# A change to a kernel

A Trainium2 kernel in Tile. Each change is traced through the code before it is run; then its result is given, and at the end why.

## The inputs

From the reference program:

~~~python
D_MODEL = 1024
BATCH = 1
SEQ = 256
DEPTH = 2
HEAD_DIM = 64
ATTN_WIDTH = D_MODEL
N_Q_HEADS = ATTN_WIDTH // HEAD_DIM
N_KV_HEADS = N_Q_HEADS // 4
Q_PER_KV = N_Q_HEADS // N_KV_HEADS
KV_WIDTH = N_KV_HEADS * HEAD_DIM
WINDOW = 128
ATTN_BLOCK = 128
D_INNER = D_MODEL
SSM_HEAD_DIM = 64
N_SSM_HEADS = D_INNER // SSM_HEAD_DIM
N_SSM_GROUPS = 2
SSM_HEADS_PER_GROUP = N_SSM_HEADS // N_SSM_GROUPS
D_STATE = 128
CONV_WIDTH = 4
CHUNK = 128
CONV_CH = D_INNER + 2 * N_SSM_GROUPS * D_STATE
MIX_WIDTH = ATTN_WIDTH + D_INNER
IN_SPLITS = tuple(int(s) for s in np.cumsum([ATTN_WIDTH, KV_WIDTH, KV_WIDTH, ATTN_WIDTH, D_INNER, CONV_CH]))
IN_WIDTH = IN_SPLITS[-1] + N_SSM_HEADS
DEEPNORM_ALPHA = (2.0 * DEPTH) ** 0.25
DEEPNORM_BETA = (8.0 * DEPTH) ** -0.25
LN_EPS = 1e-5
RMS_EPS = 1e-5
DEPTH_2 = 1
GRID_W = 64
EPS = 1e-6
D_CONV = 1024
CONV_WIDTH_2 = 3
N_HEADS = 8
N_KV_HEADS_2 = 2
HEAD_DIM_2 = 128
AXIS_DIM = HEAD_DIM_2 // 2
ROPE_THETA = 10000.0
Q_BLOCK = 128
def setup_inputs(seed=0):
    out = dict(first_inputs(seed))
    for name, value in second_inputs(seed + 1).items():
        if name != "x":
            out[name + "_2"] = value
    for name, value in third_inputs(seed + 2).items():
        if name != "x":
            out[name + "_3"] = value
    return out
def setup_inputs(seed=0):
    import zlib
    import numpy as np
    out = dict(_drawn_inputs(seed))
    spreads = {}
    factors = {'conv_b': 3.544,
     'ssm_norm_w': 3.882,
     'sinks': 4.005,
     'q_norm_g_2': 8.0,
     'k_norm_g_2': 8.0,
     'b_ada_3': 7.264,
     'norm_w_3': 7.271,
     'q_lora_norm_w_3': 8.0,
     'kv_lora_norm_w_3': 8.0,
     'w_uq_3': 3.139,
     'qn_nope_a_3': 8.0,
     'qn_rope_a_3': 8.0,
     'kn_nope_a_3': 8.0,
     'kn_rope_a_3': 8.0,
     'qn_b_3': 8.0,
     'kn_b_3': 8.0}
    for name, (base, spread) in spreads.items():
        noise = np.random.default_rng([zlib.crc32(name.encode()), seed]).standard_normal(out[name].shape)
        drawn = base * np.exp(spread * noise) if base else spread * noise
        out[name] = __import__('jax').numpy.asarray(drawn.astype(out[name].dtype))
    for name, factor in factors.items():
        out[name] = (out[name] * factor).astype(out[name].dtype)
    return out
~~~

## The kernel

This version passes the check below. Parts that the changes do not touch are left out, as marked.

~~~python
import math
from contextlib import ExitStack
from itertools import chain, cycle, islice, zip_longest
import numpy as np
import concourse.bass as bass
import concourse.tile as tile
from concourse import mybir
F32 = mybir.dt.float32
F32R = mybir.dt.float32r
I32 = mybir.dt.int32
AF = mybir.ActivationFunctionType
ALU = mybir.AluOpType
AX = mybir.AxisListType.X
PSUM = bass.MemoryType.PSUM
P = 128
T = 256
D = 1024
NT = T // P
NK = D // P
ALPHA = 4.0 ** 0.25
NEG = 1.0e30
GR = 2048
# ... lines 23 to 31 left out
PERM_ROPE = np.concatenate([np.arange(0, 128, 2), np.arange(1, 128, 2)])
class Packer:
    def __init__(self):
        self.parts, self.off, self.kt, self.at = [], {}, {}, 0
    def add(self, name, w, nkt, ncols):
        k, n = w.shape
        self.kt[name] = k // P
        w = w.reshape(k // P, P, n)
        out = []
        for c0 in range(0, n, ncols):
            c1 = min(n, c0 + ncols)
            for k0 in range(0, k // P, nkt):
                k1 = min(k // P, k0 + nkt)
                g = np.ascontiguousarray(w[k0:k1, :, c0:c1].transpose(1, 0, 2)).reshape(-1)
                out.append((self.at, k0, k1 - k0, c0, c1 - c0))
                self.parts.append(g)
                self.at += g.size
        self.off[name] = out
    def array(self):
        return np.concatenate(self.parts)
class Cols:
    def __init__(self):
        self.parts, self.off, self.n = [], {}, 0
    def add(self, name, v):
        v = np.asarray(v)
        a = v.reshape(-1, P).T
        self.off[name] = (self.n, a.shape[1])
        self.parts.append(a)
        self.n += a.shape[1]
    def array(self):
        return np.ascontiguousarray(np.concatenate(self.parts, axis=1))
class Rows:
    def __init__(self):
        self.parts, self.off, self.n = [], {}, 0
    def add(self, name, v):
        v = np.asarray(v).reshape(-1)
        self.off[name] = (self.n, v.size)
        self.parts.append(v)
        self.n += v.size
    def array(self):
        return np.ascontiguousarray(np.concatenate(self.parts or [np.zeros(1, np.float32)]))[None, :]
def consts():
    f = np.float32
    i = np.arange(P)
    c = Cols()
    c.parts.append(np.eye(P, dtype=f)); c.off["ident"] = (c.n, P); c.n += P
    c.parts.append((i[:, None] <= i[None, :]).astype(f)); c.off["U"] = (c.n, P); c.n += P
    c.parts.append((i[:, None] < i[None, :]).astype(f)); c.off["Us"] = (c.n, P); c.n += P
    c.parts.append(np.ones((P, P), f)); c.off["ones"] = (c.n, P); c.n += P
    d0 = (i[:, None] - i[None, :]).astype(f)
    j = np.arange(2 * P)
# ... lines 83 to 89 stand in the diff
    pass
def pack_block1(L, a):
    f = lambda n: np.asarray(a[n])
    w_in, w_out = f("w_in"), f("w_out")
    for l in range(2):
        w = w_in[l]
        q, k, v, za, zs, xbc, dt = np.split(w, np.cumsum([1024, 256, 256, 1024, 1024, 1536]), axis=1)
        L.pk.add(f"q{l}", q[:, PERM_ATTN], 8, 256)
        L.pk.add(f"k{l}", k, 8, 256)
        L.pk.add(f"v{l}", np.concatenate([v, dt], axis=1), 3, 272)
        L.pk.add(f"bc{l}", xbc[:, 1024:], 8, 256)
        L.pk.add(f"xs{l}", xbc[:, :1024], 8, 256)
        L.pk.add(f"za{l}", za[:, PERM_ATTN], 8, 256)
        L.pk.add(f"zs{l}", zs, 8, 256)
        wo = np.concatenate([w_out[l][1024:], w_out[l][:1024][PERM_ATTN]], axis=0)
# ... lines 105 to 113 left out
        L.rows.add(f"dtb{l}", f("dt_bias")[l])
        L.rows.add(f"alog{l}", f("a_log")[l])
        L.rows.add(f"sinks{l}", f("sinks")[l])
    L.big["lngb"] = np.ascontiguousarray(np.stack([f("ln_g"), f("ln_b")], axis=1)).reshape(2, 2 * D)
def pack_block2(L, a):
    f = lambda n: np.asarray(a[n + "_2"])[0]
    w = f("w_in")
    cb, cc, cx, q, k, v, gc, ga = np.split(w, np.cumsum([1024, 1024, 1024, 1024, 256, 256, 1024]), axis=1)
    hp = lambda m: m.reshape(m.shape[0], -1, P)[:, :, PERM_ROPE].reshape(m.shape[0], -1)
    L.pk.add("mq", hp(q), 8, 256)
    L.pk.add("mkv", np.concatenate([hp(k), v], axis=1), 4, 512)
    for i in range(4):
        s = slice(256 * i, 256 * i + 256)
# ... lines 127 to 138 left out
    L.cols.add("qng", f("q_norm_g")[PERM_ROPE])
    L.cols.add("kng", f("k_norm_g")[PERM_ROPE])
    i = np.arange(64)
    rot = np.zeros((P, P), np.float32)
    rot[i + 64, i] = -1.0
    rot[i, i + 64] = 1.0
    t = np.arange(T)
    inv = np.float32(10000.0) ** (-np.arange(0, 64, 2, dtype=np.float32) / np.float32(64))
    ang = np.concatenate([(t // 64).astype(np.float32)[:, None] * inv, (t % 64).astype(np.float32)[:, None] * inv],
                         axis=1).T
    tab = np.concatenate([rot, np.tile(np.cos(ang), (2, 1)), np.tile(np.sin(ang), (2, 1))], axis=1)
    L.big["rope2"] = np.ascontiguousarray(tab.astype(np.float32))
# ... lines 151 to 157 stand in the diff
    wm[:, 16:] = w2.reshape(16, 8, P, GR)
    L.big["wm"] = wm
def pack_block3(L, a):
    f = lambda n: np.asarray(a[n + "_3"])
    w = f("w_in")[0]
    cq, ckv, kr, ga, qb, kb, vb, fb, gb, ma, mb = np.split(
        w, np.cumsum([384, 256, 32, 512, 512, 512, 512, 8, 512, 1024]), axis=1)
    L.pk.add("ada", f("w_ada")[0], 4, 512)
    L.pk.add("kvf", np.concatenate([kr, fb, kb, vb], axis=1), 4, 356)
    L.pk.add("lora", np.concatenate([cq, ckv], axis=1), 8, 256)
    L.pk.add("ga3", ga, 8, 256)
    L.pk.add("qb", qb, 8, 256)
# ... lines 170 to 177 left out
    one = np.ones(64, np.float32)
# ... lines 179 to 186 left out
    L.rows.add("bf", f("b_f")[0])
    L.rows.add("qnr", f("qn_rope_a")[0])
    L.rows.add("knr", f("kn_rope_a")[0])
    L.big["bada"] = np.ascontiguousarray(f("b_ada")[0].reshape(6, 512))
    L.big["posn"] = np.ascontiguousarray(f("positions")[0].reshape(NT, P).T)
    i = np.arange(P)
    j = np.arange(2 * P)
    z = np.float32(0)
    q = np.concatenate([np.where(i[None, :] // 64 <= i[:, None] // 64, z, np.float32(-NEG)),
                        np.where(j[None, :] // 64 <= (i[:, None] + P) // 64, z, np.float32(-NEG)),
                        np.where(i[None, :] <= i[:, None], z, np.float32(NEG)),
                        np.where(j[None, :] <= i[:, None] + P, z, np.float32(NEG))], axis=1)
    L.big["mask3"] = np.ascontiguousarray(q.astype(np.float32))
    sel = np.zeros((P, P), np.float32)
    sel[[0, 1, 32, 64, 96]] = 1.0
# ... lines 202 to 204 left out
    inv = np.float32(10000.0) ** (-np.arange(0, 32, 2, dtype=np.float32) / np.float32(32))
    L.big["ada_c"] = np.ascontiguousarray(np.concatenate([sel, half, np.tile(inv, (P, 1))], axis=1).astype(np.float32))
class Net:
    def __init__(self, tc, L, ap, ctx, tags, raw_bufs=4, half_bufs=3, ahead=2):
        self.tc, self.nc, self.L, self.ap = tc, tc.nc, L, ap
        self.const = ctx.enter_context(tc.tile_pool(name="const", bufs=1))
# ... lines 211 to 213 left out
        self.rings = {n: cycle([f"{n}{i}" for i in range(m)]) for n, m in (("raw", raw_bufs), ("half", half_bufs))}
        self.stream = "n"
# ... lines 216 to 218 left out
        self.moe_stream([], ["raw"])
        nc = self.nc
        n = L.cst.n
        self.cst = self.const.tile([P, n], F32, name="cst")
        self.colt = self.const.tile([P, L.cols.n], F32, name="colt")
        nr = max(1, L.rows.n)
        self.rowt = self.const.tile([P, nr], F32, name="rowt")
        self.ident = self.c("ident")
        self.ones = self.c("ones")
    def consts(self):
# ... lines 229 to 231 left out
        nc.sync.dma_start(self.rowt, ap["rows"].to_broadcast([P, self.rowt.shape[1]]))
    def cut(self, t, shape):
        n = int(np.prod(shape[1:]))
        t = t[:, :n]
        if len(shape) == 3:
            t = t.rearrange("p (a b) -> p a b", a=shape[1])
# ... lines 238 to 240 left out
    def sm(self, shape, name, dt=F32):
        n = int(np.prod(shape[1:]))
        for size, bufs in ((16, 12), (64, 10 if self.stream == "s" else 4), (160, 1)):
            if n <= size:
                return self.cut(self.act.tile([P, size], dt, name=name, tag=f"{self.stream}{size}", bufs=bufs), shape)
        raise ValueError(shape)
    def tl(self, tag, shape, name, dt=F32):
        size, bufs = self.tags[tag]
        return self.cut(self.act.tile([P, size], dt, name=name, tag=tag, bufs=bufs), shape)
    def a8(self, name, tag, dt=F32):
        return self.slot(tag, name, dt)
    def c(self, name):
        o, n = self.L.cst.off[name]
        return self.cst[:, o:o + n]
# ... lines 255 to 262 left out
    def aux(self, name="aux"):
        return self.ps.tile([P, 512], F32, name=name, tag="aux", bufs=3)
    def po(self, name="o"):
        return self.ps.tile([P, 512], F32, name=name, tag="o", bufs=2)
    def slot(self, tag, name, dt=F32):
# ... lines 268 to 270 left out
    def raw(self, off, n):
        t = self.slot("raw", "raw")
        src = bass.AP(tensor=self.ap["wd"].tensor, offset=self.ap["wd"].offset + off, ap=[[n, P], [1, n]])
        self.nc.sync.dma_start(t[:, :n], src)
        return t
    def plan(self, names):
        self.todo = self.halves(names)
        self.order = []
    def halves(self, names):
        nc = self.nc
        for name in names:
            extra = list(self.extra.get(name, ()))
            left = self.count(name)
            for off, k0, nk, c0, ncol in self.L.pk.off[name]:
                t = self.raw(off, nk * ncol)
                step = GR // 2 // ncol
                for s0 in range(0, nk, step):
# ... lines 288 to 292 left out
                    src = t[:, s0 * ncol:s1 * ncol]
# ... lines 294 to 297 left out
    def prepare(self, n):
        for _ in range(n):
            nxt = next(self.todo, None)
            if nxt is not None:
                self.order.append(nxt)
# ... lines 303 to 336 left out
    def dense_t(self, name, x, nkt, evict, head=0, tail=0, done=None, side=iter(())):
        ps = {}
        parts = []
        total = self.count(name)
        for i, part in enumerate(self.weights(name)):
# ... lines 342 to 352 left out
            parts = []
    def rows_part(self, parts, tiles, x, nkt, evict, ps):
        nc = self.nc
        for k0, nk, c0, ncol, wh, wl in parts:
            step = min(512, ncol)
            for kk in range(nk):
                kt = k0 + kk
                xh, xl = x(kt)
                for t in tiles:
                    ts = slice(t * P, t * P + P)
                    for j in range(0, ncol, step):
# ... lines 364 to 369 left out
                        first, last = kt == 0, kt == nkt - 1
                        nc.tensor.matmul(o, xh[:, ts], wh[:, kk, js], start=first, stop=False, skip_group_check=True)
                        nc.tensor.matmul(o, xh[:, ts], wl[:, kk, js], start=False, stop=False, skip_group_check=True)
                        nc.tensor.matmul(o, xl[:, ts], wh[:, kk, js], start=False, stop=last, skip_group_check=True)
                        if last:
# ... lines 375 to 378 left out
    def lag(self, n):
        work, now = [], [0]
        def push(f):
            work.append((now[0] + n, f))
# ... lines 383 to 397 left out
    def rstd(self, v, shape, name):
        V = self.nc.vector
        y = self.sm(shape, name + "y")
        t = self.sm(shape, name + "t")
        V.tensor_scalar(t.bitcast(I32), v.bitcast(I32), 1, None, op0=ALU.logical_shift_right)
        V.tensor_scalar(y.bitcast(I32), t.bitcast(I32), -1.0, float(0x5F3759DF), op0=ALU.mult, op1=ALU.add)
        for _ in range(3):
            V.tensor_tensor(t, y, y, op=ALU.mult)
            V.scalar_tensor_tensor(t, t, -0.5, v, op0=ALU.mult, op1=ALU.mult)
            V.scalar_tensor_tensor(y, t, 1.5, y, op0=ALU.add, op1=ALU.mult)
        return y
    def log1p_exp_neg(self, e, shape, name):
        nc = self.nc
        w = self.sm(shape, name + "w")
        l = self.sm(shape, name + "ln")
        d = self.sm(shape, name + "d")
        r = self.sm(shape, name + "rc")
        nc.vector.tensor_scalar(w, e, 1.0, None, op0=ALU.add)
        nc.scalar.activation(l, w, AF.Ln)
        nc.vector.scalar_tensor_tensor(d, w, -1.0, e, op0=ALU.add, op1=ALU.subtract)
        nc.vector.reciprocal(r, w)
        nc.vector.tensor_tensor(d, d, r, op=ALU.mult)
        nc.vector.tensor_tensor(l, l, d, op=ALU.subtract)
        return l
    def cols_of(self, rows, evict):
        for k in range(0, NK, 4):
            pv = self.aux().rearrange("p (j q) -> p j q", j=4)
            for j in range(4):
                self.nc.tensor.transpose(pv[:, j], rows[:, (k + j) * P:(k + j + 1) * P], self.ident)
            evict(pv, k)
    def x_tile(self, rows, t, x, gain, bias=None):
        nc, V = self.nc, self.nc.vector
        xh, xl = x
        ts = slice(t * P, t * P + P)
        def ev(pv, k):
            y = None if bias is None else self.tl("ev", [P, 4, P], "xy")
            for j in range(4):
                f = k + j
                g = gain[:, f:f + 1]
                if bias is None:
                    nc.scalar.activation(xh[:, f, ts], pv[:, j], AF.Copy, scale=g)
                    V.scalar_tensor_tensor(xl[:, f, ts], pv[:, j], g, xh[:, f, ts].bitcast(F32), op0=ALU.mult,
                                           op1=ALU.subtract)
                else:
                    V.tensor_scalar(y[:, j], pv[:, j], g, bias[:, f:f + 1], op0=ALU.mult, op1=ALU.add)
            if bias is not None:
                self.split(xh[:, k:k + 4, ts], xl[:, k:k + 4, ts], y)
        self.cols_of(rows, ev)
    def new_x(self):
        return self.kt(self.a8("xh", "X", F32R)), self.kt(self.a8("xl", "Y", F32R))
    def rms_tile(self, rows, u):
        nc, V = self.nc, self.nc.vector
# ... lines 450 to 456 stand in the diff
    def silu2(self, dst, src, z):
        self.nc.scalar.activation(src, z, AF.Tanh, scale=0.5)
        self.nc.vector.scalar_tensor_tensor(dst, src, 1.0, z, op0=ALU.add, op1=ALU.mult)
    def layer1(self, l, h, x, pre, nxt):
        nc = self.nc
        V = nc.vector
        col, row = self.col, self.row
        S2 = [P, 2, T]
        xk = lambda kt: (x[0][:, kt], x[1][:, kt])
        vt = self.tl("vt", S2, "vt")
        dtr = self.sm([P, NT, 16], "dtr")
        def ev_v(ps, t, c0, n):
            nc.scalar.activation(vt[:, t], ps[:, 0:256], AF.Copy)
# ... lines 470 to 472 left out
        xsT = self.kt(self.a8("xsT", "A2"))
        bcT = self.tl("bcT", [P, 4, T], "bcT")
        cw, cb = self.cwh
        def conv(ps, f0, dst):
            u = self.tl("ev", [P, 2, T + 3], "cvin")
            V.memset(u[:, :, 0:3], 0.0)
            nc.scalar.activation(u[:, :, 3:], ps, AF.Copy)
            acc = self.tl("ev", S2, "cvacc")
# ... lines 481 to 486 left out
            th = self.tl("ev", S2, "cvth")
            nc.scalar.activation(th, acc, AF.Tanh)
            V.scalar_tensor_tensor(dst, th, 1.0, acc, op0=ALU.add, op1=ALU.mult)
        self.dense_f(f"bc{l}", x, lambda ps, m: conv(ps, 8 + m, bcT[:, m:m + 2]))
        M4 = [self.a8("M", slot).rearrange("p (q c j l) -> p q c j l", q=2, c=NT, j=4) for slot in ("A4", "A5")]
        Cs = self.a8("Cs", "A1").rearrange("p (q j l) -> p q j l", q=4, j=4)
        scan = chain(self.ssd_decays(steps[1], bcT, M4, Cs), self.ssd(l, steps, M4, Cs, xsT, bcT))
        self.dense_f(f"xs{l}", x, lambda ps, m: conv(ps, m, xsT[:, m:m + 2]), scan, 2)
        qT = self.kt(self.a8("qT", "A0"))
        kT = self.tl("kT", S2, "kT")
        self.dense_f(f"k{l}", x, lambda ps, m: nc.scalar.activation(kT, ps, AF.Copy), scan)
        self.dense_f(f"q{l}", x, lambda ps, m: nc.scalar.activation(qT[:, m:m + 2], ps, AF.Copy), scan)
        self.drain(scan)
        oT = self.kt(self.a8("oT", "A1"))
        attn = self.attention1(l, qT, kT, vt, oT)
        zs, za = self.kt(self.a8("zs", "A4")), self.kt(self.a8("za", "A5"))
        sh, sl = self.kt(self.a8("sh", "A3", F32R)), self.kt(self.a8("sl", "A6", F32R))
        self.dense_f(f"zs{l}", x, lambda ps, m: self.silu2(zs[:, m:m + 2], self.tl("ev", S2, "zth"), ps), attn)
# ... lines 505 to 507 left out
        self.dense_f(f"za{l}", x, lambda ps, m: self.silu2(za[:, m:m + 2], self.tl("ev", S2, "zth"), ps), norm)
        self.drain(norm)
        ah, al = self.kt(self.a8("ah", "A0", F32R)), self.kt(self.a8("al", "A4", F32R))
# ... lines 511 to 516 left out
        def done(t):
            self.stream = "n"
            st = self.sm([P, 2, 6], "bnst")
            mv = self.sm([P, 2], "bnmv")
            ve = self.sm([P, 1], "bnve")
            for j in range(2):
                V.bn_stats(st[:, j], h[:, t, j * 512:(j + 1) * 512])
            V.bn_aggr(mv, st)
            V.tensor_scalar(ve, mv[:, 1:2], 1e-5, None, op0=ALU.add)
            rs = self.rstd(ve, [P, 1], "ln")
            V.tensor_scalar(h[:, t], h[:, t], mv[:, 0:1], rs, op0=ALU.subtract, op1=ALU.mult)
            nxt(t)
        pre()
        self.dense_t(f"wo{l}", xo, 16, ev_o, tail=self.half_bufs + len(self.extra.get(f"wo{l}", ())), done=done)
    def attention1(self, l, qT, kT, vt, oT):
        nc, V = self.nc, self.nc.vector
        dist = self.c("dist")
        sink = self.row(f"sinks{l}")
        self.stream = "a"
        sink8 = self.sm([P, 16], "sink8")
        V.tensor_scalar(sink8, sink, 8.0, None, op0=ALU.mult)
        KS = ((0, slice(0, 128)), (1, slice(128, 384)))
        S, inv = {}, {}
        def scores(gp):
            s = S[gp] = [self.tl("s4", [P, 4, 384], "s4") for p in range(2)]
            for i in range(4):
                pp = [self.aux(), self.aux()]
# ... lines 544 to 554 left out
        def softmax(gp):
            s = S[gp]
            inv[gp] = self.sm([P, 2, 4, 2], "inv")
            for p in range(2):
                kv = 2 * gp + p
                self.stream = "a"
                mx = self.sm([P, 4, 2], "mx")
                nb = self.sm([P, 4, 2], "nb")
                es = self.sm([P, 4, 2], "es")
# ... lines 564 to 572 left out
                for i in range(4):
                    for b, ks in KS:
                        nc.scalar.activation(s[p][:, i, ks], s[p][:, i, ks], AF.Exp, bias=nb[:, i, b:b + 1], scale=0.125,
                                             accum_out=sm[:, i, b:b + 1])
# ... lines 577 to 612 left out
        nc, V = self.nc, self.nc.vector
        row = self.row
        self.stream = "s"
# ... lines 616 to 620 left out
        V.scalar_tensor_tensor(dt, dtr, 0.0, lp, op0=ALU.max, op1=ALU.add)
# ... lines 622 to 635 left out
        nc, V = self.nc, self.nc.vector
# ... lines 637 to 664 left out
        nc, V = self.nc, self.nc.vector
# ... lines 666 to 708 left out
    def gated_norm(self, l, g, z2, sh, sl):
        nc, V = self.nc, self.nc.vector
        pr = self.mm("pr")
        prv = pr.rearrange("p (g t) -> p g t", g=2)
        for gg in range(2):
# ... lines 714 to 727 left out
            rs = self.rstd(ve, [P, 2], "gn")
# ... lines 729 to 738 left out
        nc, V = self.nc, self.nc.vector
# ... lines 740 to 771 left out
    def mixer(self, h, x, done):
        nc, V = self.nc, self.nc.vector
# ... lines 774 to 793 left out
        self.stream = "s"
# ... lines 795 to 809 left out
        nc.scalar.activation(k1, pkv, AF.Copy, scale=col("kng"))
# ... lines 811 to 829 left out
        self.stream = "s"
# ... lines 831 to 834 left out
        ah, al = self.kt(self.a8("ah", "A3", F32R)), self.kt(self.a8("al", "A4", F32R))
        side = self.attention2(qT, kT, vt, sc, ah, al)
        ch, cl = self.kt(self.a8("ch", "A5", F32R)), self.kt(self.a8("cl", "A6", F32R))
        for i in range(4):
            m0 = 2 * i
            cc = self.tl("ev", S2, "ccs")
            u = self.tl("ev", [P, 2, T + 2], "cvu")
            acc = self.tl("ev", S2, "cva")
            def ev_cc(ps, m):
                nc.scalar.activation(cc, ps, AF.Copy)
# ... lines 845 to 861 left out
        gc, ga = self.kt(self.a8("gc", "A0")), self.kt(self.a8("ga", "A1"))
        self.dense_f("mgc", x, lambda ps, m: nc.scalar.activation(gc[:, m:m + 2], ps, AF.Tanh, scale=0.5))
        self.dense_f("mga", x, lambda ps, m: nc.scalar.activation(ga[:, m:m + 2], ps, AF.Tanh, scale=0.5))
        mh, ml = self.kt(self.a8("mh", "A2", F32R)), self.kt(self.a8("ml", "X", F32R))
        self.dense_f("mco", (ch, cl), lambda ps, m: V.scalar_tensor_tensor(gc[:, m:m + 2], gc[:, m:m + 2], 1.0, ps,
                                                                           op0=ALU.add, op1=ALU.mult))
        self.fetch(2)
        def ev_ao(ps, m):
            ms = slice(m, m + 2)
            V.scalar_tensor_tensor(ga[:, ms], ga[:, ms], 1.0, ps, op0=ALU.add, op1=ALU.mult)
            V.tensor_tensor(gc[:, ms], gc[:, ms], ga[:, ms], op=ALU.add)
            nc.scalar.activation(mh[:, ms], gc[:, ms], AF.Copy, scale=0.5)
            V.scalar_tensor_tensor(ml[:, ms], gc[:, ms], 0.5, mh[:, ms].bitcast(F32), op0=ALU.mult, op1=ALU.subtract)
        self.dense_f("mao", (ah, al), ev_ao)
        self.fetch(4)
        self.dense_t("mo", lambda kt: (mh[:, kt], ml[:, kt]), NK,
                     lambda ps, t, c0, n: V.tensor_tensor(h[:, t, c0:c0 + n], h[:, t, c0:c0 + n], ps, op=ALU.add),
                     tail=self.half_bufs, done=done)
    def attention2(self, qT, kT, vt, sc, ah, al):
        nc, V = self.nc, self.nc.vector
        for kv in range(2):
            pr = self.a8("pr", ("A1", "A2")[kv]).rearrange("p (h t k) -> p h t k", h=4, t=NT)
            self.stream = "a"
            mx = self.sm([P, 4, 2], "mx")
            sm = self.sm([P, 4, 2], "sm")
            for i in range(4):
                hd = 4 * kv + i
                pv = self.aux().rearrange("p (t k) -> p t k", t=NT)
                for t in range(NT):
                    nc.tensor.matmul(pv[:, t], qT[:, hd, t * P:t * P + P], kT[:, kv], start=True, stop=True)
                V.tensor_reduce(mx[:, i], pv, axis=AX, op=ALU.max)
                V.scalar_tensor_tensor(mx[:, i], mx[:, i], -1.0, sc.rearrange("p (t h) -> p h t", t=NT)[:, hd],
                                       op0=ALU.mult, op1=ALU.mult)
                for t in range(NT):
                    nc.scalar.activation(pr[:, i, t], pv[:, t], AF.Exp, bias=mx[:, i, t:t + 1],
                                         scale=sc[:, 8 * t + hd:8 * t + hd + 1], accum_out=sm[:, i, t:t + 1])
                yield
            V.reciprocal(sm, sm)
# ... lines 900 to 902 left out
            yield
            for t in range(NT):
                o = self.po("o0")
                for b in range(NT):
                    ps = self.aux()
                    for i in range(4):
                        nc.tensor.transpose(ps[:, i * P:(i + 1) * P], pr[:, i, t, b * P:(b + 1) * P], self.ident)
                    pt = self.tl("at", [P, 512], "pt")
                    nc.scalar.activation(pt, ps, AF.Copy)
                    nc.tensor.matmul(o, vt[:, b, kv * P:kv * P + P], pt, start=b == 0, stop=b == 1)
                    yield
                ov = o.rearrange("p (i q) -> p i q", i=4)
# ... lines 915 to 937 stand in the diff
            for j in range(4):
# ... lines 939 to 1007 stand in the diff
        W = self.tl("ev", [P, NT, 4, 32], "W")
        s3 = [P, 4, 32]
        for t in range(NT):
            V.tensor_tensor(S[:, t], self.c("iota")[:, None, :].to_broadcast(s3), pos4[:, t, :, None].to_broadcast(s3),
                            op=ALU.is_equal)
            V.tensor_tensor(W[:, t], S[:, t], w4[:, t, :, None].to_broadcast(s3), op=ALU.mult)
        Sv = S.rearrange("p t e s -> p t (e s)")
        Wv = W.rearrange("p t e s -> p t (e s)")
        xg = self.tl("b4", [P, NK, P], "xg")
        for k in range(0, NK, 4):
            ps = self.aux()
            for j in range(4):
# ... lines 1020 to 1022 left out
            for j in range(4):
                nc.scalar.activation(xg[:, k + j], ps[:, j * P:(j + 1) * P], AF.Copy,
                                     scale=self.col("n2g")[:, k + j:k + j + 1])
        pw = self.aux()
        for t in range(NT):
            nc.tensor.transpose(pw[:, t * P:(t + 1) * P], Wv[:, t], self.ident)
        wt = self.tl("ev", [P, T], "wt")
        V.tensor_copy(wt, pw[:, :T])
        p1, p3 = self.mm("p1"), self.mm("p3")
        for k in range(NK):
            for w, ps in ((0, p1), (1, p3)):
                raw = [x.rearrange("p (e f) -> p e f", e=2) for x in load(2 * k + w)]
                for e in range(4):
                    es = slice(32 * e, 32 * e + 32)
                    nc.tensor.matmul(ps[es], xg[:, k, es], raw[e // 2][:, e % 2], start=k == 0, stop=k == NK - 1, tile_position=(0, 32 * e))
        hs = self.tl("at", [P, 512], "hs")
        nc.scalar.activation(hs, p1, AF.Silu)
        V.tensor_tensor(hs, hs, p3, op=ALU.mult)
        ph = self.aux()
        for f in range(4):
# ... lines 1043 to 1069 stand in the diff
    def fetch(self, n):
        for _ in range(n):
            g, j = divmod(len(self.wm), 24)
# ... lines 1073 to 1081 stand in the diff
                if 24 * g + j == 383:
                    last()
                return self.wm[24 * g + j]
            return f
        for g in range(16):
# ... lines 1087 to 1097 stand in the diff
        V.tensor_copy(ni, n)
        rounds = nc.values_load(ni[0:1, 0:1], min_val=0, max_val=7)
        pos2 = self.const.tile([P, NT, 64], F32, name="pos2")
        V.tensor_scalar(pos2, pos, -32.0, None, op0=ALU.add)
        with tc.For_i(0, rounds, 1):
            with tc.For_i(0, 16, 1) as g:
                def load(j):
                    src = self.ap["wm"][bass.ds(g, 1), j].rearrange("o p n -> (o p) n")
                    t = [self.tl("s4", [P, GR // 2], "wm") for _ in range(2)]
                    for i in range(2):
                        nc.sync.dma_start(t[i], src[:, i * (GR // 2):(i + 1) * (GR // 2)])
                    return t
                es = bass.ds(g * 4, 4)
                p4 = self.sm([P, NT, 4], "p4")
                w4 = self.sm([P, NT, 4], "w4")
                V.tensor_copy(p4, pos2[:, :, es])
                V.tensor_copy(w4, Wt[:, :, es])
                self.moe_group(u, p4, w4, load, h, "b4")
            V.tensor_scalar(pos2, pos2, -32.0, None, op0=ALU.add)
    def ada(self):
        nc, V = self.nc, self.nc.vector
        ac = self.const.tile([P, P + 2 + 16], F32, name="ada_c")
        nc.gpsimd.dma_start(ac, self.ap["ada_c"])
        sel, self.half, self.inv3 = ac[:, 0:P], ac[:, P:P + 2], ac[:, P + 2:P + 18]
        cT = self.col("c3")
        adac = self.const.tile([P, 16], F32, name="adac")
        self.gate3 = self.const.tile([P, D], F32, name="gate3")
        self.shift3 = adac[:, 0:8]
        self.wsc3 = self.const.tile([P, 8], F32, name="wsc3")
        for n in range(6):
            ps = self.mm()
            for k0 in range(2):
                off, _, nk, _, ncol = self.L.pk.off["ada"][2 * n + k0]
                raw = self.raw(off, GR).rearrange("p (k c) -> p k c", k=4)
                yield
                for j in range(4):
                    nc.tensor.matmul(ps[32 * j:32 * j + 32], cT[:, 4 * k0 + j:4 * k0 + j + 1].to_broadcast([P, 32]), raw[:, j],
                                     start=k0 == 0, stop=k0 == 1, tile_position=(0, 32 * j))
                yield
            part = self.tl("ev", [P, 512], "part")
# ... lines 1138 to 1140 left out
            pb = self.aux()
            if n < 4:
                for j in range(4):
                    nc.tensor.matmul(pb[:, j:j + 1], part[:, j * P:(j + 1) * P], sel[:, 0:1], start=True, stop=True)
                V.tensor_copy(adac[:, 4 * n:4 * n + 4], pb[:, 0:4])
            else:
                nc.tensor.matmul(pb, sel, part, start=True, stop=True)
                V.tensor_copy(self.gate3[:, (n - 4) * 512:(n - 3) * 512], pb)
        V.scalar_tensor_tensor(self.wsc3, adac[:, 8:16], 1.0, self.col("nw3"), op0=ALU.add, op1=ALU.mult)
    def tables3(self):
        nc, V = self.nc, self.nc.vector
        self.stream = "s"
# ... lines 1153 to 1160 left out
        parts, rest = [], 2.0 * math.pi
        for b in (5, 13, 21, 29, 37):
            p_ = math.floor(rest * 2.0 ** b) / 2.0 ** b
            parts.append(p_)
            rest -= p_
        big = 1.5 * 2.0 ** 23
        self.cs3 = self.const.tile([P, NT, 32], F32, name="cos3")
        self.sn3 = self.const.tile([P, NT, 32], F32, name="sin3")
        for quarter, dst in ((0.25, self.cs3), (0.0, self.sn3)):
# ... lines 1170 to 1175 left out
            for p_ in parts:
# ... lines 1177 to 1184 left out
    def head_rstd(self, x, sq, n, name):
        nc, V = self.nc, self.nc.vector
        a, b = x.shape[1], x.shape[2]
        nc.scalar.activation(sq, x, AF.Square)
        ss = self.sm([P, a, b], name + "ss")
        V.tensor_reduce(ss, sq, axis=AX, op=ALU.add)
        V.tensor_scalar(ss, ss, 1.0 / n, 1e-6, op0=ALU.mult, op1=ALU.add)
        return self.rstd(ss, [P, a, b], name)
    def rotate3(self, dst, x, tmp, heads):
        V = self.nc.vector
        sh, s2 = [P, NT, heads, 32], [P, NT, heads, 16]
# ... lines 1196 to 1198 left out
        V.tensor_tensor(x, x, cs.to_broadcast(sh), op=ALU.mult)
# ... lines 1200 to 1204 left out
    def attend3(self, kind, qT, kT, v, gate2, yh, yl, mask, qsc=None, cum=None):
        nc, V = self.nc, self.nc.vector
# ... lines 1207 to 1209 left out
        def scores(hp):
            S[hp] = []
            pp = [self.aux(), self.aux()]
# ... lines 1213 to 1217 left out
            for p in range(2):
# ... lines 1219 to 1221 left out
                mx = self.sm([P, 2], "mx3")
# ... lines 1223 to 1238 left out
                for b, ks in KS:
                    nc.scalar.activation(s[:, ks], s[:, ks], AF.Exp, bias=mx[:, b:b + 1], scale=scale,
                                         accum_out=sm[:, b:b + 1])
# ... lines 1242 to 1269 left out
    def block3(self, h, x, out):
        nc, V = self.nc, self.nc.vector
# ... lines 1272 to 1314 left out
        self.stream = "n"
        pn = self.aux("pn")
# ... lines 1317 to 1374 left out
    def fox_start(self, krf, kb, kbT, pq):
        nc, V = self.nc, self.nc.vector
        self.stream = "s"
# ... lines 1378 to 1384 left out
        V.scalar_tensor_tensor(lf, lf, 0.0, lp, op0=ALU.min, op1=ALU.subtract)
# ... lines 1386 to 1388 left out
        self.stream = "s"
# ... lines 1390 to 1399 left out
        for m in range(0, 4, 2):
            pv = self.aux().rearrange("p (m t) -> p m t", m=2)
# ... lines 1402 to 1404 left out
            nc.scalar.activation(kbT[:, m:m + 2], pv, AF.Copy, scale=self.col("knb"))
            yield
        self.stream = "s"
# ... lines 1408 to 1410 left out
        V.tensor_scalar(qsc, self.rstd(qv, [P, 16], "qbr"), 0.125, None, op0=ALU.mult)
        self.fox = qsc, cum
        yield
    def mla_start(self, qa, ka, krf, qaT, kaT):
        nc, V = self.nc, self.nc.vector
        row, col = self.row, self.col
        sqk = self.a8("sq3", "A2")[:, :1536].rearrange("p (t h d) -> p t h d", t=NT, h=8)
        rt = self.tl("at", [P, NT, 8, 32], "rt")
        s32 = [P, NT, 8, 32]
        for xa, wh in ((qa, "q"), (ka, "k")):
            self.stream = "s"
            ns = self.head_rstd(xa[:, :, :, 0:64], sqk[:, :, :, 0:64], 64, wh + "ns")
            V.tensor_tensor(xa[:, :, :, 0:64], xa[:, :, :, 0:64], ns[:, :, :, None].to_broadcast([P, NT, 8, 64]), op=ALU.mult)
            yield
        self.stream = "s"
        xr = qa[:, :, :, 64:96]
        rs = self.head_rstd(xr, sqk[:, :, :, 64:96], 32, "qrs")
        V.tensor_tensor(xr, xr, rs[:, :, :, None].to_broadcast(s32), op=ALU.mult)
        V.tensor_tensor(xr, xr, row("qnr")[:, None, None, :].to_broadcast(s32), op=ALU.mult)
        self.rotate3(xr, xr, rt, 8)
        yield
        self.stream = "s"
        k1 = krf[:, :, 0:32].rearrange("p t (o d) -> p t o d", o=1)
        rs = self.head_rstd(k1, rt[:, :, 0:1], 32, "krs")
        V.tensor_tensor(k1, k1, rs[:, :, :, None].to_broadcast([P, NT, 1, 32]), op=ALU.mult)
        V.tensor_tensor(k1, k1, row("knr")[:, None, None, :].to_broadcast([P, NT, 1, 32]), op=ALU.mult)
        self.rotate3(ka[:, :, :, 64:96], k1, rt[:, :, 0:1], 1)
        yield
        for xa, dst, g in ((qa, qaT, "q96"), (ka, kaT, "k96")):
            for hd in range(0, 8, 2):
                pv = self.aux().rearrange("p (m t) -> p m t", m=2)
# ... lines 1442 to 1444 left out
                nc.scalar.activation(dst[:96, hd:hd + 2], pv[:96], AF.Copy, scale=col(g)[:96])
                if hd % 4:
                    yield
def make_layout(a, blocks=(1, 2, 3)):
    L = Layout()
    L.pk, L.cols, L.rows, L.cst, L.big = Packer(), Cols(), Rows(), consts(), {}
    if 1 in blocks:
        x = np.asarray(a["x"])[0]
        L.big["xT"] = np.ascontiguousarray(x.T.reshape(NK, P, T).transpose(1, 0, 2))
        L.big["x"] = np.ascontiguousarray(x.reshape(NT, P, D).transpose(1, 0, 2))
# ... lines 1455 to 1459 left out
    arrays = {"wd": L.pk.array(), "cols": L.cols.array(), "rows": L.rows.array(), "cst": L.cst.array(), **L.big}
    return L, arrays
TAGS = dict(kT=(512, 1), vt=(512, 1), bcT=(1024, 1), ev=(520, 6), at=(512, 6), b4=(1024, 2), s4=(1536, 2))
# ... lines 1463 to 1465 left out
DENSE3 = (["kvf", "qb", "lora", "gb3", "ga3", "uq", "ukv", "mb3", "ma3", "brb", "bra", "out3"])
EARLY = ["A5", "A6", "A4", "A3", "A1", "A0", "half", "half", "half", "A2", "X", "raw", "raw", "raw", "raw"]
def build(tc, L, ap, out):
    with ExitStack() as ctx:
        net = Net(tc, L, ap, ctx, TAGS)
        net.extra = EXTRA
        h = net.const.tile([P, NT, D], F32, name="hres")
        net.plan(DENSE)
        x = net.block1(h)
        net.back = net.ada()
        u8 = []
        def to_route(t):
            if t == 0:
# ... lines 1479 to 1499 stand in the diff
    from concourse.bass_utils import run_bass_kernel_spmd
    L, arrays = make_layout(inputs)
    nc = bacc.Bacc("TRN2", target_bir_lowering=False, num_devices=1)
    ap, feed = {}, {}
    for n, v in arrays.items():
        feed[f"in_{n}_dram"] = v
        ap[n] = nc.dram_tensor(f"in_{n}_dram", v.shape, mybir.dt.from_np(v.dtype), kind="ExternalInput").ap()
    out = nc.dram_tensor("out_0_dram", (P, NT, D), F32, kind="ExternalOutput").ap()
    with tile.TileContext(nc) as tc:
        build(tc, L, ap, out)
    r = run_bass_kernel_spmd(nc, [feed], core_ids=[0])
    y = np.asarray(r.results[0]["out_0_dram"])
    return np.ascontiguousarray(y.transpose(1, 0, 2)).reshape(1, T, D)
~~~

## The check

Each version is built for the chip and then run in the instruction-level simulator with its race detector on. The run must end, and the outputs must be finite and agree with the reference within bounds. A version can fail by a data race, a semaphore race, a deadlock, NaN or inf, wrong values, a read of memory that it has not written, or a refusal by the build. The simulator fills memory that was never written with NaN and refuses most reads of bytes that still belong to an earlier tile. Tile gives a tile its slot at its first write; tiles of one tag take their slots in the order in which the code first writes them, while other ready work may be reordered; a deadlock over slots is found when the kernel is built.

## Change 1, to the kernel above

~~~diff
--- before.py
+++ after.py
@@ -83,7 +83,8 @@
     d1 = (i[:, None] - j[None, :] + P).astype(f)
     dm = np.concatenate([d0, d1], axis=1)
     dm = np.where((dm >= 0) & (dm < P), dm, f(NEG)).astype(f)
-    c.parts.append(np.tile(np.arange(32, dtype=f), (P, 1))); c.off["iota"] = (c.n, 32); c.n += 32
+    c.parts.append(np.tile(np.arange(1, 33, dtype=f), (P, 1))); c.off["iota"] = (c.n, 32); c.n += 32
+    c.parts.append(np.tile(np.arange(8, 0, -1, dtype=f), (P, 1))); c.off["down"] = (c.n, 8); c.n += 8
     c.parts.append(dm); c.off["dist"] = (c.n, 384); c.n += 384
     return c
 class Layout:
@@ -151,7 +152,7 @@
     wr = np.concatenate([f("w_group"), f("w_router")], axis=1)
     L.big["wr"] = np.ascontiguousarray(wr.reshape(NK, P, 72).transpose(1, 0, 2))
     w1, w3 = (f(n).reshape(16, 4, 8, P, 512).transpose(0, 2, 3, 1, 4) for n in ("w1", "w3"))
-    w2 = f("w2").reshape(16, 2, 2, 4, P, D).transpose(0, 3, 1, 4, 2, 5)
+    w2 = f("w2").reshape(16, 4, 4, P, 2, 512).transpose(0, 4, 2, 3, 1, 5)
     wm = np.empty((16, 24, P, GR), np.float32)
     wm[:, 0:16:2] = w1.reshape(16, 8, P, GR)
     wm[:, 1:16:2] = w3.reshape(16, 8, P, GR)
@@ -450,7 +451,21 @@
         ss = self.sm([P, 1], "rmss")
         nc.scalar.activation(u, rows, AF.Square, accum_out=ss)
         V.tensor_scalar(ss, ss, 1.0 / D, 1e-6, op0=ALU.mult, op1=ALU.add)
-        V.tensor_scalar(u, rows, self.rstd(ss, [P, 1], "rms"), None, op0=ALU.mult)
+        rs = self.rstd(ss, [P, 1], "rms")
+        V.tensor_scalar(u, rows, rs, None, op0=ALU.mult)
+        return rs
+    def rms_half(self, rows, u, n, ss):
+        nc, V = self.nc, self.nc.vector
+        self.stream = "n"
+        ns = slice(512 * n, 512 * n + 512)
+        s = self.sm([P, 1], "rmss")
+        nc.scalar.activation(u[:, ns], rows[:, ns], AF.Square, accum_out=s)
+        if n == 0:
+            V.tensor_scalar(s, s, 1.0 / D, 1e-6, op0=ALU.mult, op1=ALU.add)
+            ss.append(s)
+        else:
+            V.scalar_tensor_tensor(s, s, 1.0 / D, ss[0], op0=ALU.mult, op1=ALU.add)
+            V.tensor_scalar(u, rows, self.rstd(s, [P, 1], "rms"), None, op0=ALU.mult)
     def split(self, hi, lo, src, eng=None):
         self.nc.scalar.activation(hi, src, AF.Copy)
         (eng or self.nc.vector).tensor_tensor(lo, src, hi.bitcast(F32), op=ALU.subtract)
@@ -915,23 +930,20 @@
                 hs, ts = slice(4 * kv, 4 * kv + 4), slice(t * P, t * P + P)
                 nc.scalar.activation(ah[:, hs, ts], ov, AF.Copy)
                 V.tensor_tensor(al[:, hs, ts], ov, ah[:, hs, ts].bitcast(F32), op=ALU.subtract)
-    def first_max(self, x, mx, shape, name):
+    def first_max(self, x, mx, name):
         V = self.nc.vector
-        n = shape[2]
-        iota = self.c("iota")[:, None, :n].to_broadcast(shape)
-        c = self.sm(shape, name + "c")
-        i = self.sm(shape[:2], name + "i")
-        V.tensor_tensor(c, x, mx[:, :, None].to_broadcast(shape), op=ALU.is_lt)
-        V.scalar_tensor_tensor(c, c, 64.0, iota, op0=ALU.mult, op1=ALU.add)
-        V.tensor_reduce(i, c, axis=AX, op=ALU.min)
-        V.tensor_tensor(c, iota, i[:, :, None].to_broadcast(shape), op=ALU.is_equal)
+        c = self.sm([P, 8], name + "c")
+        i = self.sm([P, 1], name + "i")
+        V.scalar_tensor_tensor(c, x, mx, self.c("down"), op0=ALU.is_ge, op1=ALU.mult)
+        V.tensor_reduce(i, c, axis=AX, op=ALU.max)
+        V.tensor_scalar(c, c, i, None, op0=ALU.is_equal)
         return c
     def route_start(self):
         wr = self.tl("bcT", [P, NK, 72], "wr")
         self.nc.gpsimd.dma_start(wr, self.ap["wr"])
-        return wr, self.tl("at", [P, NT, 72], "lg")
-    def route_tile(self, u, t, wr, lg):
-        nc = self.nc
+        return wr, self.tl("at", [P, NT, 64], "A"), self.const.tile([P, NT, 64], F32, name="Wt")
+    def route_tile(self, rows, rs, t, wr, A, Wt):
+        nc, V = self.nc, self.nc.vector
         pl = self.aux("pl")
         def ev(pv, k):
             y = self.tl("ev", [P, 4, P], "uT")
@@ -939,69 +951,63 @@
                 f = k + j
                 nc.scalar.activation(y[:, j], pv[:, j], AF.Copy, scale=self.col("n2g")[:, f:f + 1])
                 nc.tensor.matmul(pl[:, :72], y[:, j], wr[:, f], start=f == 0, stop=f == NK - 1)
-        self.cols_of(u, ev)
-        nc.vector.tensor_copy(lg[:, t], pl[:, :72])
-    def route(self, lg):
-        nc, V = self.nc, self.nc.vector
+        self.cols_of(rows, ev)
         self.stream = "s"
-        s8 = [P, NT, 8]
-        b8 = lambda x: x[:, :, None].to_broadcast(s8)
-        gl = lg[:, :, 0:8]
-        gm = self.sm([P, NT], "gm")
+        lg = self.tl("at", [P, 72], "lg")
+        V.tensor_scalar(lg, pl[:, :72], rs, None, op0=ALU.mult)
+        s8 = [P, 8]
+        gl = lg[:, 0:8]
+        gm = self.sm([P, 1], "gm")
         V.tensor_reduce(gm, gl, axis=AX, op=ALU.max)
-        og = self.first_max(gl, gm, s8, "og")
-        ge = self.sm(s8, "ge")
-        pg = self.sm([P, NT], "pg")
-        V.tensor_tensor(ge, gl, b8(gm), op=ALU.subtract)
-        nc.scalar.activation(ge, ge, AF.Exp)
-        V.tensor_reduce(pg, ge, axis=AX, op=ALU.add)
-        V.reciprocal(pg, pg)
-        e4 = self.sm([P, NT, 8, 8], "e4")
+        og = self.first_max(gl, gm, "og")
+        e4 = self.tl("at", [P, 8, 8], "e4")
         sel = self.sm(s8, "sel")
-        for t in range(NT):
-            V.tensor_tensor(e4[:, t], lg[:, t, 8:72].rearrange("p (g e) -> p g e", g=8),
-                            og[:, t, :, None].to_broadcast([P, 8, 8]), op=ALU.mult)
-            V.tensor_reduce(sel[:, t], e4[:, t].rearrange("p g e -> p e g"), axis=AX, op=ALU.add)
-        v1 = self.sm([P, NT], "v1")
-        v2 = self.sm([P, NT], "v2")
+        V.tensor_tensor(e4, lg[:, 8:72].rearrange("p (g e) -> p g e", g=8), og[:, :, None].to_broadcast([P, 8, 8]), op=ALU.mult)
+        V.tensor_reduce(sel, e4.rearrange("p g e -> p e g"), axis=AX, op=ALU.add)
+        v1 = self.sm([P, 1], "v1")
+        v2 = self.sm([P, 1], "v2")
         V.tensor_reduce(v1, sel, axis=AX, op=ALU.max)
-        o1 = self.first_max(sel, v1, s8, "o1")
+        o1 = self.first_max(sel, v1, "o1")
         s2 = self.sm(s8, "s2")
         V.scalar_tensor_tensor(s2, o1, -NEG, sel, op0=ALU.mult, op1=ALU.add)
         V.tensor_reduce(v2, s2, axis=AX, op=ALU.max)
-        o2 = self.first_max(s2, v2, s8, "o2")
-        w2 = self.sm([P, NT], "w2")
-        w1 = self.sm([P, NT], "w1")
+        o2 = self.first_max(s2, v2, "o2")
+        a8 = self.sm(s8, "a8s")
+        V.tensor_tensor(a8, o1, o2, op=ALU.add)
+        place = lambda dst, src: V.tensor_tensor(dst[:, t].rearrange("p (g e) -> p g e", g=8),
+                                                 og[:, :, None].to_broadcast([P, 8, 8]),
+                                                 src[:, None, :].to_broadcast([P, 8, 8]), op=ALU.mult)
+        place(A, a8)
+        ge = self.sm(s8, "ge")
+        pg = self.sm([P, 1], "pg")
+        V.tensor_scalar(ge, gl, gm, None, op0=ALU.subtract)
+        nc.scalar.activation(ge, ge, AF.Exp, accum_out=pg)
+        V.reciprocal(pg, pg)
+        w2 = self.sm([P, 1], "w2")
+        w1 = self.sm([P, 1], "w1")
         V.tensor_tensor(w2, v2, v1, op=ALU.subtract)
         nc.scalar.activation(w2, w2, AF.Exp)
         V.tensor_scalar(w1, w2, 1.0, None, op0=ALU.add)
         V.reciprocal(w1, w1)
         V.tensor_tensor(w1, w1, pg, op=ALU.mult)
         V.tensor_tensor(w2, w2, w1, op=ALU.mult)
-        a8 = self.sm(s8, "a8s")
-        V.tensor_tensor(a8, o1, o2, op=ALU.add)
-        V.tensor_tensor(o1, o1, b8(w1), op=ALU.mult)
-        V.tensor_tensor(o2, o2, b8(w2), op=ALU.mult)
-        V.tensor_tensor(o1, o1, o2, op=ALU.add)
-        A = self.tl("at", [P, NT, 64], "A")
-        Wt = self.const.tile([P, NT, 64], F32, name="Wt")
-        for t in range(NT):
-            for dst, src in ((A, a8), (Wt, o1)):
-                V.tensor_tensor(dst[:, t].rearrange("p (g e) -> p g e", g=8),
-                                og[:, t, :, None].to_broadcast([P, 8, 8]),
-                                src[:, t, None, :].to_broadcast([P, 8, 8]), op=ALU.mult)
+        V.tensor_scalar(o1, o1, w1, None, op0=ALU.mult)
+        V.scalar_tensor_tensor(o1, o2, w2, o1, op0=ALU.mult, op1=ALU.add)
+        place(Wt, o1)
+    def route(self, A):
+        nc, V = self.nc, self.nc.vector
         pp = self.aux("pp")
         nc.tensor.matmul(pp[:, 0:64], self.c("Us"), A[:, 0], start=True, stop=True)
-        nc.tensor.matmul(pp[:, 64:128], self.c("Us"), A[:, 1], start=True, stop=False)
-        nc.tensor.matmul(pp[:, 64:128], self.ones, A[:, 0], start=False, stop=True)
-        nc.tensor.matmul(pp[:, 128:192], self.ones, A[:, 0], start=True, stop=False)
-        nc.tensor.matmul(pp[:, 128:192], self.ones, A[:, 1], start=False, stop=True)
+        nc.tensor.matmul(pp[:, 64:128], self.ones, A[:, 0], start=True, stop=False)
+        nc.tensor.matmul(pp[:, 64:128], self.c("Us"), A[:, 1], start=False, stop=True)
         pos = self.const.tile([P, NT, 64], F32, name="pos")
         V.scalar_tensor_tensor(pos, pp[:, 0:128].rearrange("p (t e) -> p t e", t=NT), 1.0, A, op0=ALU.add, op1=ALU.mult)
-        V.tensor_scalar(pos, pos, -1.0, None, op0=ALU.add)
-        cnt = self.sm([P, 1], "cnt")
-        V.tensor_reduce(cnt, pp[:, 128:192], axis=AX, op=ALU.max)
-        return pos, Wt, cnt
+        pn = self.aux("pn")
+        nc.tensor.matmul(pn[:, 0:64], self.ones, A[:, 0], start=True, stop=False)
+        nc.tensor.matmul(pn[:, 0:64], self.ones, A[:, 1], start=False, stop=True)
+        cnt = self.const.tile([P, 1], F32, name="cnt")
+        V.tensor_reduce(cnt, pn[:, 0:64], axis=AX, op=ALU.max)
+        return pos, cnt
     def moe_group(self, u, pos4, w4, load, h, ytag="s4", done=None):
         nc, V = self.nc, self.nc.vector
         S = self.tl("ev", [P, NT, 4, 32], "S")
@@ -1043,27 +1049,23 @@
             nc.tensor.transpose(ph[:, f * P:(f + 1) * P], hs[:, f * P:(f + 1) * P], self.ident)
         hT = self.tl("at", [P, 4, P], "hT")
         V.tensor_copy(hT, ph.rearrange("p (f s) -> p f s", f=4))
-        py = [self.po("py0"), self.po("py1")]
-        for f in range(4):
-            for q in range(2):
-                raw = load(16 + 2 * f + q)
-                for j in range(2):
-                    e = 2 * q + j
-                    es = slice(32 * e, 32 * e + 32)
-                    for n in range(2):
-                        nc.tensor.matmul(py[n][es], hT[:, f, es], raw[j][:, n * 512:(n + 1) * 512], start=f == 0,
-                                         stop=f == 3, tile_position=(0, 32 * e))
         y = self.tl(ytag, [P, D], "y")
         for n in range(2):
-            nc.scalar.activation(y[:, n * 512:(n + 1) * 512], py[n], AF.Copy)
-        for t in range(NT):
-            for n in range(2):
+            py = self.po("py")
+            ns = slice(n * 512, (n + 1) * 512)
+            for f in range(4):
+                raw = [x.rearrange("p (e c) -> p e c", e=2) for x in load(16 + 4 * n + f)]
+                for e in range(4):
+                    es = slice(32 * e, 32 * e + 32)
+                    nc.tensor.matmul(py[es], hT[:, f, es], raw[e // 2][:, e % 2], start=f == 0, stop=f == 3,
+                                     tile_position=(0, 32 * e))
+            nc.scalar.activation(y[:, ns], py, AF.Copy)
+            for t in range(NT):
                 ps = self.aux()
-                ns = slice(n * 512, (n + 1) * 512)
                 nc.tensor.matmul(ps, wt[:, t * P:(t + 1) * P], y[:, ns], start=True, stop=True)
                 V.tensor_tensor(h[:, t, ns], h[:, t, ns], ps, op=ALU.add)
-            if done:
-                done(t)
+                if done:
+                    done(t, n)
     def moe_stream(self, early, ring):
         self.wm_slots = chain(early, cycle(ring))
         self.wm = []
@@ -1073,9 +1075,8 @@
             t = self.slot(next(self.wm_slots), "wm")
             self.nc.sync.dma_start(t, self.ap["wm"][g, j])
             self.wm.append((t[:, :GR // 2], t[:, GR // 2:]))
-    def moe_block(self, h, u, lg, done, last=lambda: None):
-        pos, Wt, cnt = self.route(lg)
-        self.moe_rest(u, pos, Wt, cnt, h)
+    def moe_block(self, h, u, A, Wt, last, done):
+        pos, cnt = self.route(A)
         def load(g):
             def f(j):
                 self.fetch(24 * g + j + 1 - len(self.wm))
@@ -1087,11 +1088,13 @@
             es = slice(4 * g, 4 * g + 4)
             self.stream = "n"
             self.moe_group(u, pos[:, :, es], Wt[:, :, es], load(g), h, done=done if g == 15 else None)
+            if g == 0:
+                self.fetch(2)
+                self.moe_rest(u, pos, Wt, cnt, h)
     def moe_rest(self, u, pos, Wt, cnt, h):
         nc, V, tc = self.nc, self.nc.vector, self.tc
         th = self.sm([P, 8], "th")
-        V.tensor_scalar(th, self.c("iota")[:, 0:8], 32.0, 32.0, op0=ALU.mult, op1=ALU.add)
-        V.tensor_scalar(th, th, cnt, None, op0=ALU.is_lt)
+        V.tensor_scalar(th, self.c("iota")[:, 0:8], 32.0, cnt, op0=ALU.mult, op1=ALU.is_lt)
         n = self.sm([P, 1], "nr")
         V.tensor_reduce(n, th, axis=AX, op=ALU.add)
         ni = self.const.tile([P, 1], I32, name="ni")
@@ -1479,21 +1482,22 @@
                 u = net.a8("un", "Y")
                 u8.extend([u[:, :D], u[:, D:]])
                 u8.extend(net.route_start())
-            net.rms_tile(h[:, t], u8[t])
-            net.route_tile(u8[t], t, *u8[2:])
+            net.route_tile(h[:, t], net.rms_tile(h[:, t], u8[t]), t, *u8[2:])
         net.moe_stream(EARLY, EARLY)
         net.mixer(h, x, to_route)
         net.drain(net.back)
-        net.fetch(len(EARLY) - 6 - 4)
+        net.fetch(len(EARLY) - 6)
         net.tables3()
-        x3 = []
-        def to_x3(t):
-            if t == 0:
-                x3.extend(net.new_x())
-            u = net.tl("s4", [P, D], "un")
-            net.rms_tile(h[:, t], u)
-            net.x_tile(u, t, x3, net.wsc3, net.shift3)
-        net.moe_block(h, u8[:2], u8[3], to_x3, lambda: net.plan(DENSE3) or net.prepare(3))
+        x3, un, ss = [], [], [[], []]
+        def to_x3(t, n):
+            if n == 0:
+                if t == 0:
+                    x3.extend(net.new_x())
+                un.append(net.tl(("b4", "s4")[t], [P, D], "un"))
+            net.rms_half(h[:, t], un[t], n, ss[t])
+            if n == 1:
+                net.x_tile(un[t], t, x3, net.wsc3, net.shift3)
+        net.moe_block(h, u8[:2], *u8[3:], lambda: net.plan(DENSE3) or net.prepare(3), to_x3)
         net.block3(h, x3, out)
 def kernel(**inputs):
     import concourse.bacc as bacc
~~~

### Trace

1. Hunks in order.
 - consts: `iota` becomes 1..32; new `down` = 8..1 adds 8 columns (32 bytes per partition) to `cst`.
 - w2 packing: wm rows 16 to 23 reordered.
 - `rms_tile` returns `rs`; new `rms_half`.
 - `first_max` is rewritten per tile, using `down`.
 - `route_start` gives `wr`, A (tag "at"), Wt (const). `route_tile` does the whole per-token routing; `route` keeps only the prefix counts (pp, pn in "aux"; cnt in const).
 - `moe_group`: second half is n-outer, with one `py` (tag "o") per n and `done(t, n)`.
 - `moe_block`: `moe_rest` moves after group 0, behind `fetch(2)`; `th` becomes one op.
 - `build`: fetch count 5 becomes 9; `un` takes b4/s4; the normalisation runs by halves.

2. Iota base. `pos` is `(pp + 1) * A` and the subtraction of 1 is gone. A chosen token with prefix 0 has pos 1 and matches iota[0]=1; prefix 31 gives 32 and matches the last. An unchosen token has 0 and matches nothing. For overflow, `pos2 = pos - 32`: 33 becomes 1, 0 becomes -32. `th` tests 32,64,...,256 `< cnt`, the same thresholds as the old iota*32+32. With cnt at most 256 the count is at most 7, within `max_val=7`. Printed users of iota agree; any in left-out lines cannot be judged.

3. `first_max`. `(x >= mx) * down` gives 8-k at maxima, 0 elsewhere; the max is the first maximum, and `is_equal` marks it alone because i is at least 1. mx and i are [P,1] fp32 pointers. `s2` sends the first choice to about -1e30, so o2 picks the second. Values are those of the old form.

4. Logits from raw h. `cols_of(rows, ev)` transposes h[:, t]; y gets the n2g gain; pl[token, 72] is then multiplied by `rs`, one value per token partition. rs is constant over the contraction, so it factors out. `lg` takes one PSUM input plus a pointer scalar, which is legal. u8[t] is still written by `rms_tile` for the gather. Only rounding changes.

5. Small-tile slots in `route_tile`, tag s16, 12 buffers. First writes: gm, og c, og i, sel, v1, o1 c, o1 i, s2, v2, o2 c, o2 i, a8 make twelve. The thirteenth, ge, is written by `V.tensor_scalar(ge, gl, gm, ...)`, which reads gm. Would ge need gm's slot and deadlock? Only under strict rotation. In the passing code the fourteenth first write was w2, which under rotation would land on og's slot, while og was read by the Wt placement that needs w2; that build would have deadlocked. Slots therefore come from whichever are free, and at ge the slots of og i, sel, o1 i, s2, o2 i and a8 are dead. Live at once: of gm, og, v1, v2, o1, o2, then ge, pg, w2, w1 ten at most, plus rs at t=1, since t=0 left the stream at "s". No cycle.

6. Tag "at", 6 buffers: lg0, e4, A, lg1, e4. A is held from the first `place` to `route`, as the old lg was held. Each t writes its half of A and Wt, so both are fully written before `route` or a group reads them. `u8` = [u0, u1, wr, A, Wt]; `*u8[2:]` and `*u8[3:]` match the signatures.

7. `route`. In pp, columns 0:64 close before 64:128 open; the second group starts with ones·A0 and adds Us·A1, the right prefix. The Trainium skill's PSUM page says `first_mm` clears bits over the bank and not data, so columns 0:64 survive. pn has its own bank and the total. cnt is in const and survives group 0.

8. w2 layout. Reshape (16, e4, f4, P, n2, 512), transposed to (g, n, f, P, e, c), so row 16+4n+f has free index e*512+c. The two halves hold e=0,1 and e=2,3; `raw[e // 2][:, e % 2]` picks [P,512] for e. Loads run 16..19 for n=0 and 20..23 for n=1. Output py[32e:32e+32] with `tile_position=(0, 32 * e)`: four quadrants of one bank, each started at f=0 and stopped at f=3. The skill lets column tiles share a bank on disjoint partitions. ACT reads py after all sixteen matmuls through Tile's dependency.

9. Prefetch slots. EARLY has 15 names; the mixer's `fetch(2)` and `fetch(4)` take 6, the new 9 complete the list with four raws. Do the raws still hold live tiles? `net.drain(net.back)` precedes the fetch, so ada's reads have been emitted. Index 15 returns to A5, whose tenant index 0 was read at j=0. After group 0, 24 are fetched; `fetch(2)` takes indices 24 and 25, A2 and X, whose tenants 9 and 10 were consumed in group 0.

10. `moe_rest` mid-block. The loop uses s4 for two load halves and b4 for xg and y. Group 0's y (s4) and xg (b4) have their last readers before the loop. pos and Wt are only read there; pos2 is separate. Indices 24 and 25 stay live across the loop in ring slots the body never allocates. h additions commute, and group 15 follows the loop. Its sm tiles now use stream "n", which has 12 buffers too.

11. `done(t, n)` runs (0,0), (1,0), (0,1), (1,1). At n=0 the square reads h[:, t, 0:512], already final for group 15. s is S0/D+eps; at n=1 it is S1/D plus that. `un[0]` in b4 sits beside xg, `un[1]` in s4 beside y: two of two each. At n=1 u is wholly overwritten from the complete row before `x_tile`. X's last wm index is 370 and Y's u8 was last read by group 15's gather, both before x3's first write.

12. `last()` fires at load 383, before that tile's matmuls are emitted. Index 383 mod 15 = 8 is a half slot, so the third of the prepared halves waits for those matmuls. The matmuls need hT and the DMA only, not the prepared halves; the circle does not close.

13. Space: 32 bytes of cst and a small cnt are added, while e4 leaves the 160-wide tag; growth is negligible. `th` mixes an immediate and an fp32 pointer, which the skill's scalar-operand rules permit.

14. Weighing: no fault is found. The riskiest new access is ge's slot in s16, closed by the old w2 order; next is the reordered w2, closed by `raw[e // 2][:, e % 2]`. A pass is expected, with residual risk in unseen iota users and slot holders.

Verdict before the run: it passes the check (chance of passing: 88 in 100).

### Result

The version passed the check.

## Why change 1 passed

A near version deadlocked:

~~~text
DeadlockException: Deadlock detected!
Tile un_11126 (needed by I-11128, InstActivation from kernel.py::462) is waiting for a slot of tag 's4' of pool 'act' (bufs=2); all of that tag's slots are held by un_11119, y_11087.
Tile whl_11264 (needed by I-11265, InstActivation from kernel.py::295) is waiting for a slot of tag 'half0' of pool 'act' (bufs=1); all of that tag's slots are held by whl_11153.
Tile whl_11269 (needed by I-11270, InstActivation from kernel.py::295) is waiting for a slot of tag 'half1' of pool 'act' (bufs=1); all of that tag's slots are held by whl_11156.
[cut]
~~~

From that version to this one:

~~~diff
--- before.py
+++ after.py
@@ -1494,5 +1494,5 @@
                 if t == 0:
                     x3.extend(net.new_x())
-                un.append(net.tl("s4", [P, D], "un"))
+                un.append(net.tl(("b4", "s4")[t], [P, D], "un"))
             net.rms_half(h[:, t], un[t], n, ss[t])
             if n == 1:
~~~

The tight place is `un` in `to_x3`, now written while group 15 is unfinished. `done(t, n)` runs (0,0), (1,0), (0,1), (1,1), so both `un` tiles get their first write at n=0. At that point `y`, in tag s4 with 2 buffers, still lacks its second half. Each `un` lives until its `x_tile` at n=1.

The kept line is `net.tl(("b4", "s4")[t], [P, D], "un")`. In s4 stand `y` and `un[1]`; in b4 `un[0]` has at most `xg` beside it. That is at most two tiles for two buffers in each.

The near version put both in s4, three tiles for two buffers. Its message says exactly this: `un_11126`, needed by I-11128, waits on s4, held by `un_11119` and `y_11087`. I-11128 is likely the `AF.Square` of (1,0). `un_11119` is freed only after (0,1), and `y_11087` only after the n=1 half, whose `nc.scalar.activation(y[:, ns], py, AF.Copy)` follows I-11128 in code on the same engine. How the scheduler closes the circle there is not shown; the half0 and half1 waits are likely consequences, since the list is cut. The buffer count comes from the code and the message.

On a chip. No chip run of this version is shown, and a pass in the simulator leaves that open.

The trace in hindsight. The forecast was right. Step 11 decided it: it ran the four `done` calls and placed "`un[0]` in b4 sits beside xg, `un[1]` in s4 beside y", two of two each. It did not spell out that two `un` tiles in s4 would make three. Step 14 nevertheless named other places as riskiest.

Recounted: twelve first writes precede `ge`; w2 was fourteenth before; 383 mod 15 is 8; index 370 is the last on X; indices 24 and 25 fall on A2 and X.

The pass settles the open slot doubts of steps 5, 9 and 12 for this build. Steps 2 and 9 rested partly on left-out lines: unseen iota users and slot holders.

To carry over. When a callback is moved inside a loop so that its tiles are first written before the producer's tile is finished, count per tag every tile alive between first write and last read against `bufs`, including the producer's own tile.
